# A change to a kernel

A Trainium2 kernel in Tile for eight cores. Each change is traced through the code before it is run; then its result is given, and at the end why.

## The inputs

From the reference program:

~~~python
D_MODEL = 1024
BATCH = 1
SEQ = 512
DEPTH = 2
HEAD_DIM = 64
ROPE_DIMS = HEAD_DIM // 4
ROPE_THETA = 500000.0
Q_BLOCK = 128
CONV_W = 3
CONV_WIDTH = 512
DIFF_HEADS = 4
DIFF_V_DIM = 2 * HEAD_DIM
NSA_HEADS = 8
NSA_GROUPS = 2
NSA_HPG = NSA_HEADS // NSA_GROUPS
CMP_BLOCK = 32
CMP_STRIDE = 16
SEL_BLOCK = 64
SEL_TOPK = 16
N_LOCAL_SEL = 2
WINDOW = 512
PHI_HIDDEN = 128
BRANCH_WIDTH = 512
N_BRANCHES = 3
D_FF = 2816
ALPHA = (2 * DEPTH) ** 0.25
BETA = (8 * DEPTH) ** -0.25
LN_EPS = 1e-5
NEG = -1e30
BIG = 1e30
COL_SIZES = (CONV_WIDTH, CONV_WIDTH, CONV_WIDTH,
             DIFF_HEADS * 2 * HEAD_DIM, DIFF_HEADS * 2 * HEAD_DIM, DIFF_HEADS * DIFF_V_DIM,
             NSA_HEADS * HEAD_DIM, 6 * NSA_GROUPS * HEAD_DIM, N_BRANCHES * NSA_HEADS,
             N_BRANCHES * D_MODEL)
D_IN = sum(COL_SIZES)
SPLIT_POINTS = tuple(int(c) for c in np.cumsum(COL_SIZES)[:-1])
kernel_name = 'hybrid_conv_diffattn_nsa_trunk'
_drawn_inputs = setup_float32
def setup_float32(seed: int = 0) -> dict:
    key = jax.random.key(0)
    k = jax.random.split(key, 20)
    def nrm(kk, shape, scale):
        return jax.random.normal(kk, shape, jnp.float32) * scale
    return {
        'x': nrm(k[0], (BATCH, SEQ, D_MODEL), 1.0),
        'w_in': nrm(k[1], (DEPTH, D_MODEL, D_IN), D_MODEL ** -0.5),
        'conv_a_w': nrm(k[2], (DEPTH, CONV_W, CONV_WIDTH), CONV_W ** -0.5),
        'diff_lambda': nrm(k[3], (DEPTH, 4, HEAD_DIM), 0.1),
        'diff_subln': 1.0 + nrm(k[4], (DEPTH, DIFF_V_DIM), 0.02),
        'nsa_cmp_pos': nrm(k[5], (DEPTH, 2, CMP_BLOCK, HEAD_DIM), 0.1),
        'nsa_phi_w1': nrm(k[6], (DEPTH, 2, CMP_BLOCK * HEAD_DIM, PHI_HIDDEN), (CMP_BLOCK * HEAD_DIM) ** -0.5),
        'nsa_phi_w2': nrm(k[7], (DEPTH, 2, PHI_HIDDEN, HEAD_DIM), PHI_HIDDEN ** -0.5),
        'w_branch': nrm(k[8], (DEPTH, N_BRANCHES, BRANCH_WIDTH, D_MODEL), BRANCH_WIDTH ** -0.5),
        'w_o': nrm(k[9], (DEPTH, D_MODEL, D_MODEL), BETA * D_MODEL ** -0.5),
        'ln1_g': 1.0 + nrm(k[10], (DEPTH, D_MODEL), 0.02),
        'ln1_b': nrm(k[11], (DEPTH, D_MODEL), 0.02),
        'ffn_w_up': nrm(k[12], (DEPTH, D_MODEL, 2 * D_FF), D_MODEL ** -0.5),
        'ffn_conv_w': nrm(k[13], (DEPTH, CONV_W, 2 * D_FF), CONV_W ** -0.5),
        'ffn_conv_b': nrm(k[14], (DEPTH, 2 * D_FF), 0.02),
        'ffn_w_down': nrm(k[15], (DEPTH, D_FF, D_MODEL), BETA * D_FF ** -0.5),
        'ln2_g': 1.0 + nrm(k[16], (DEPTH, D_MODEL), 0.02),
        'ln2_b': nrm(k[17], (DEPTH, D_MODEL), 0.02),
    }
def setup_float32(seed=0):
    import zlib
    import numpy as np
    out = dict(_drawn_inputs(seed))
    spreads = {}
    factors = {'diff_lambda': 6.817, 'diff_subln': 8.0, 'nsa_cmp_pos': 8.0, 'ffn_conv_b': 5.922}
    for name, (base, spread) in spreads.items():
        noise = np.random.default_rng([zlib.crc32(name.encode()), seed]).standard_normal(out[name].shape)
        drawn = base * np.exp(spread * noise) if base else spread * noise
        out[name] = __import__('jax').numpy.asarray(drawn.astype(out[name].dtype))
    for name, factor in factors.items():
        out[name] = (out[name] * factor).astype(out[name].dtype)
    return out
def setup_inputs():
    return {k: jnp.asarray(v).astype(jnp.bfloat16) for k, v in setup_float32(0).items()}
~~~

## The kernel

This version passes the check below. Parts that the changes do not touch are left out, as marked.

~~~python
import math
import ml_dtypes
import numpy as np
import concourse.bass as bass
from concourse import mybir
AF = mybir.ActivationFunctionType
ALU = mybir.AluOpType
AX = mybir.AxisListType
BF = mybir.dt.bfloat16
F32 = mybir.dt.float32
S = 512
D = 1024
DEPTH = 2
DFF = 2816
FC = DFF // 8
ALPHA = (2 * DEPTH) ** 0.25
EPS = 1e-5
NEGM = -1e30
NCMP = 31
ZC = 547
ALL8 = ("core_a", "core_b", "hbm")
DBG = None
def input_shard_spec():
    return {
        "conv_a_w": (None, None, ALL8),
        "w_branch": (None, None, None, ALL8),
        "w_o": (None, None, ALL8),
        "ffn_w_down": (None, ALL8, None),
    }
# ... lines 30 to 68 left out
def kernel(tc, ins, outs):
    nc = tc.nc
    out = outs[0]
    V, A, P, T = nc.vector, nc.scalar, nc.gpsimd, nc.tensor
# ... lines 73 to 84 left out
    NTB, NTP, NTF = tb.shape[1], tp.shape[2], tf.shape[1]
    def dbg(name, ap):
        if DBG is not None:
            DBG(nc, name, ap)
    from contextlib import ExitStack
    with ExitStack() as es:
# ... lines 91 to 96 left out
        def MM():
            return pmm.tile([128, 512], F32, tag="mm", name="mm")
        TT = MM
        cb = cpool.tile([128, NTB], BF, name="cb")
        xt = one.tile([128, 4, D], BF, tag="xt", name="xt")
# ... lines 102 to 105 left out
        cp = cpool.tile([128, NTP], BF, name="cp")
        cf = cpool.tile([128, NTF], F32, name="cf")
# ... lines 108 to 112 left out
        nhalf = cpool.tile([128, 2], F32, name="nhalf")
        V.memset(nhalf[:], -0.5)
        yR = [xpool.tile([128, 8, 384], BF, name=f"yR{h}") for h in range(2)]
        mdh = [xpool.tile([128, 4096], BF, name=f"mdh{h}") for h in range(2)]
# ... lines 117 to 119 left out
        gR = [[xpool.tile([128, 8, 256], BF, name=f"gR{n}{h}") for h in range(2)] for n in range(2)]
        sR = [[xpool.tile([128, 8, 4], F32, name=f"sR{n}{h}") for h in range(2)] for n in range(2)]
        cR = [xpool.tile([128, 8, 192], BF, name=f"cR{h}") for h in range(2)]
# ... lines 123 to 126 left out
        def seg(l, off, wd):
            return w_in[l][:, bass.ds(off, wd)].rearrange("(k p) c -> p k c", p=128)
        def loads(l, s, which, gated):
            def go(dst, src):
                if gated[0]:
                    z = dst
                    while len(z.shape) > 2:
                        z = z[:, 0]
                    V.memset(z[0:1, 0:1], 0.0)
                nc.sync.dma_start(out=dst, in_=src)
            if "wt" in which:
                s.wt = wpool.tile([128, 8, ZC], BF, tag="wt", name=f"wt{l}")
# ... lines 139 to 155 left out
            if "w1" in which:
                s.w1 = wpool.tile([128, 32, 128], BF, tag="w1", name=f"w1_{l}")
                s.w2 = wpool.tile([128, 2, 64], BF, tag="w2", name=f"w2_{l}")
# ... lines 159 to 165 left out
            if "wg" in which:
                s.wg = wpool.tile([128, 8, 384], BF, tag="wg", name=f"wg{l}")
# ... lines 168 to 170 left out
            if "br" in which:
                wac = wpool.tile([128, 8, 128], BF, tag="wac", name=f"wac{l}")
                wb = wpool.tile([128, 4, 128], BF, tag="wb", name=f"wb{l}")
                wo = wpool.tile([128, 8, 128], BF, tag="wo", name=f"wo{l}")
# ... lines 175 to 183 left out
            if "ffn" in which:
                wu = wpool.tile([128, 8, 768], BF, tag="wu", name=f"wu{l}")
                wd_ = wpool.tile([128, 3, D], BF, tag="wd", name=f"wd{l}")
# ... lines 187 to 204 left out
        L = [St() for _ in range(DEPTH)]
# ... lines 206 to 217 left out
        ones_f = cpool.tile([1, 128], F32, name="ones_f")
        V.memset(ones_f[:], 1.0)
        flg = cpool.tile([128, 3], F32, name="flg")
        cch = cpool.tile([128, 3, 4, 16], F32, name="cch")
        sch = cpool.tile([128, 3, 4, 16], F32, name="sch")
# ... lines 223 to 225 left out
        r1 = one.tile([1, 2 * 192], BF, name="r1")
        P.dma_start(out=r1[:], in_=ins["conv_a_w"].rearrange("l j c -> (l j c)").rearrange("(a f) -> a f", a=1))
        posr = one.tile([32, 2, 2, 64], BF, name="posr")
        P.dma_start(out=posr[:], in_=ins["nsa_cmp_pos"].rearrange("l v j d -> j l v d"))
        lr = one.tile([1, 2, 4, 64], BF, name="lr")
        P.dma_start(out=lr[:], in_=ins["diff_lambda"].rearrange("(a l) v d -> a l v d", a=1))
        rows = one.tile([128, 128], BF, name="rows")
# ... lines 233 to 237 left out
        rows2 = one.tile([8, 2, FC], BF, name="rows2")
# ... lines 239 to 245 left out
        gbo = [cpool.tile([2, 2, 128], BF, name=f"gbo{n}") for n in range(2)]
# ... lines 247 to 252 left out
        gbf = cpool.tile([2, D], BF, name="gbf")
# ... lines 254 to 264 left out
        prm = cpool.tile([128, 128], F32, name="prm")
        fpr = cpool.tile([128, 6, 8], F32, name="fpr")
        gbT = cpool.tile([128, 2, 2, 8, 2], BF, name="gbT")
        caw = cpool.tile([128, 2, 3, 64], BF, name="caw")
        nlam = cpool.tile([128, 2], F32, name="nlam")
        slg = cpool.tile([128, 2], F32, name="slg")
        posT = cpool.tile([128, 2, 32], BF, name="posT")
        diag = [cpool.tile([128, 6, 3, 128], BF, name=f"dg{l}") for l in range(2)]
        def own(ln, gb, l):
            i = 64 + 2 * (2 * ln + gb) + l
            return prm[:, i : i + 1]
        gh = cpool.tile([128, 2], F32, name="gh")
        def fconv(l, au, j, t):
            i = 3 * l + j if j < 3 else 6 + l
            return fpr[:, 3 * au + t, i : i + 1]
        nl = one.tile([1, 2], F32, name="nl")
        def params0():
            lp = one.tile([1, 2, 2, 64], F32, name="lp")
            lr4 = lr[:].rearrange("a l (v w) d -> a l v w d", w=2)
            V.tensor_tensor(lp[:], lr4[:, :, :, 0, :], lr4[:, :, :, 1, :], ALU.mult)
            ls = one.tile([1, 2, 2], F32, name="ls")
            V.tensor_reduce(ls[:], lp[:], AX.X, ALU.add)
            A.activation(ls[:], ls[:], AF.Exp)
            V.tensor_tensor(nl[:], ls[:, :, 1], ls[:, :, 0], ALU.subtract)
            for l in range(2):
                li = 0.8 - 0.6 * math.exp(-0.3 * l)
                V.tensor_scalar(nl[:, l : l + 1], nl[:, l : l + 1], -li, None, ALU.add)
        def params1():
            pt = TT()
            T.matmul(pt[:, 0:384], ones_b[0:1, :], r1[:], start=True, stop=True)
            T.matmul(pt[:, 384:386], ones_f[0:1, :], nl[:], start=True, stop=True)
            for l in range(2):
                T.matmul(pt[:, 400 + 32 * l : 432 + 32 * l], posr[:, l].rearrange("j v d -> j (v d)"), ident[0:32, 0:32], start=True, stop=True)
            V.tensor_copy(caw[:], pt[:, 0:384].rearrange("p (l j c) -> p l j c", l=2, j=3))
            V.tensor_copy(nlam[:], pt[:, 384:386])
            V.tensor_copy(posT[:], pt[:, 400:464].rearrange("p (l j) -> p l j", l=2))
        def params2():
            pt = TT()
            T.matmul(pt[:, 0:128], rows[:], ident, start=True, stop=True)
# ... lines 304 to 322 left out
        def make_diag(l):
            for t in range(6):
                for j in range(3):
                    if j == 1:
                        V.tensor_scalar(diag[l][:, t, j, :], ident, fconv(l, t // 3, j, t % 3), None, ALU.mult)
                    else:
                        A.activation(diag[l][:, t, j, :], ident, AF.Copy, scale=fconv(l, t // 3, j, t % 3))
                yield
        pfq = [iter(())]
        def bcast(dst, src, pfn=4, a2a=False):
            sem = cc.sems[semi[0]]
            semi[0] += 1
            if a2a:
                cc.remote_dma_broadcast_einops(dst, src, remote_sem=sem, rearrange="R p S f -> S p R f")
            else:
                cc.remote_dma_broadcast_einops(dst, src, remote_sem=sem, repeat="R p f -> S p R f")
            cc.wait_inc(sem, 16, acquire=[dst])
            for _ in range(pfn):
                next(pfq[0], None)
        class Norm:
            def __init__(self, l, n, h, col=True):
                self.col = col
                st = work.tile([128, 2, 2], F32, tag="st", name="st")
                V.tensor_reduce(st[:].rearrange("p b s -> p (b s)"), sR[n][h][:].rearrange("p r s -> p s r"), AX.X, ALU.add)
                m2 = work.tile([128, 2], F32, tag="m2", name="m2")
                V.tensor_tensor(m2[:], st[:, :, 0], st[:, :, 0], ALU.mult)
                ve = work.tile([128, 2], F32, tag="ve", name="ve")
                V.scalar_tensor_tensor(ve[:], st[:, :, 1], EPS, m2[:], ALU.add, ALU.subtract)
                self.rstd = work.tile([128, 2], F32, tag="rstd", name="rstd", bufs=4)
                P.tensor_tensor(self.rstd[:], ve[:], nhalf[:, 0:2], ALU.pow)
                self.nsb = work.tile([128, 2, 3], BF, tag="nsb", name="nsb", bufs=4)
# ... lines 354 to 356 left out
            def fin(self):
# ... lines 358 to 367 left out
                self.rows = work.tile([2, 256], BF, tag="lnr", name="lnr", bufs=4)
                V.tensor_copy(self.rows[:], pt[0:2, 256:512])
                if self.col:
                    self.bc = work.tile([128, 256], F32, tag="lbc", name="lbc", bufs=4)
                    A.copy(self.bc[:], pt[:, 0:256])
        def gw(dst, w, ln, l, ncol):
# ... lines 374 to 376 left out
            gc = one.tile([128, 9, 2], BF, tag="gc", name="gc")
# ... lines 378 to 386 left out
            for c0 in range(0, nt, 4):
                pt = MM()
                c1 = min(c0 + 4, nt)
                for c in range(c0, c1):
                    n = min(128, ncol - 128 * c)
                    T.matmul(pt[0:2, 128 * (c - c0) : 128 * (c - c0) + n], gc[0:n, c, :], ident[0:n, 0:n], start=True, stop=True)
                m = min(ncol, 128 * c1) - 128 * c0
                V.tensor_copy(dst[:, 128 * c0 : 128 * c0 + m], pt[0:2, 0:m])
            yield
        def resid_send(l, n, h, ps, scale):
            r = work.tile([128, 256], BF, tag="r", name="r")
            rg = work.tile([128, 256], BF, tag="rg", name="rg", bufs=4)
            sq = work.tile([128, 256], BF, tag="sq", name="sq")
            if (l, n, h) == (DEPTH - 1, 1, 1):
                A.activation(r[:], ps, AF.Copy, scale=scale)
                V.tensor_scalar(rg[:], r[:], own(n, 0, l), None, ALU.mult)
                bcast(gR[n][h][:], rg[:], 0)
                A.activation(sq[:], r[:], AF.Square)
            else:
                A.activation(rg[:], ps, AF.Copy, scale=own(n, 0, l) if n else gh[:, l : l + 1])
                bcast(gR[n][h][:], rg[:], 0)
                A.activation(r[:], ps, AF.Copy, scale=scale)
                A.activation(sq[:], ps, AF.Square, scale=scale)
            def send():
                pt = TT()
                for b in range(2):
                    T.matmul(pt[:, 2 * b : 2 * b + 1], r[:, 128 * b : 128 * b + 128], ones_b[:, 0:1], start=True, stop=True)
                    T.matmul(pt[:, 2 * b + 1 : 2 * b + 2], sq[:, 128 * b : 128 * b + 128], ones_b[:, 0:1], start=True, stop=True)
                ss = work.tile([128, 4], F32, tag="ss4", name="ss4", bufs=4)
                V.tensor_scalar(ss[:], pt[:, 0:4], 1.0 / D, None, ALU.mult)
                bcast(sR[n][h][:], ss[:], (4 + 2 * h) if n else 6 * (1 - h))
            return rg, send
        evi = [0]
        def evac(dst, src, sc=None):
            evi[0] += 1
            if evi[0] % 2:
                if sc is None:
                    V.tensor_copy(dst, src)
                else:
                    V.tensor_scalar(dst, src, sc, None, ALU.mult)
            else:
                A.activation(dst, src, AF.Copy, scale=1.0 if sc is None else sc)
        def layer_tiles(l):
            s = L[l]
            s.vsw = one.tile([128, 4, 2, 65], BF, tag="vsw", name="vsw")
            s.vd = one.tile([128, 4, 129], BF, tag="vd", name="vd")
            s.zc = one.tile([128, 4, 195], BF, tag="zc", name="zc")
            P.memset(s.vsw[:, :, :, 64:65], 1.0)
            P.memset(s.vd[:, :, 128:129], 1.0)
            s.kdT = one.tile([128, 512], BF, tag="kdT", name="kdT")
            s.qdT = one.tile([128, 256], BF, tag="qdT", name="qdT")
            s.kswT = one.tile([128, 512], BF, tag="kswT", name="kswT")
            s.nqT = one.tile([128, 512], BF, tag="nqT", name="nqT")
            s.kcvT = one.tile([128, 512], BF, tag="kcvT", name="kcvT")
            s.yt = one.tile([128, 4, 128], BF, tag="yt", name="yt")
            s.up = one.tile([128, 4, 3, 64], BF, tag="up", name="up")
            s.ng = one.tile([128, 4, 3], F32, tag="ng", name="ng")
            s.tg = one.tile([128, 3, 512], BF, tag="tg", name="tg")
            s.oc = one.tile([128, 4, 64], F32, tag="oc", name="oc")
            s.hb = one.tile([128, 2], F32, tag="hb", name="hb")
            s.hg = one.tile([128, 2, NCMP], BF, tag="hg", name="hg")
            s.kcc = one.tile([64, NCMP], BF, tag="kcc", name="kcc")
            s.xa = work.tile([128, 512], BF, tag="xa", name="xa")
            s.nin = [None, None]
            s.zs = [None, None]
            s.nmid = [None, None]
            s.rg1 = [None, None]
            s.rg2 = [None, None]
        def ffn_tiles(l):
            s = L[l]
            s.hbuf = one.tile([128, 6, 514], BF, tag="xt", name="hbuf")
            P.memset(s.hbuf[:, :, 0:2], 0.0)
            s.xb = work.tile([128, 512], BF, tag="xa", name="xb")
            s.gbu = one.tile([2, 768], BF, tag="gbu", name="gbu")
            return gw(s.gbu, s.ffn[0], 0, l, 768)
        def fold_in(l):
            s = L[l]
            s.gbz = one.tile([2, ZC], BF, name="gbz")
            s.gbg = one.tile([2, 384], BF, name="gbg")
            yield from gw(s.gbz, s.wt, 1, l - 1, ZC)
            yield from gw(s.gbg, s.wg, 1, l - 1, 384)
        def ropes():
            for i in range(3):
                cb4, sb4 = (t[:, i].rearrange("p (h u) d -> p h u d", h=2) for t in (cch, sch))
                V.tensor_scalar(cb4, c6[:, :, 0:2], -1.0, flg[:, i : i + 1], ALU.add, ALU.mult)
                V.tensor_scalar(sb4, s6[:, :, 0:2], flg[:, i : i + 1], None, ALU.mult)
            V.tensor_scalar(cch[:], cch[:], 1.0, None, ALU.add)
        def Z(l, h):
            s = L[l]
            xh = gR[1][h]
            zc = s.zc
            zs = work.tile([128, 960], BF, tag="zs", name="zs")
            s.zs[h] = zs
            zch = zs[:, 0:192].rearrange("p (u d b) -> p u b d", u=3, b=2)
            znv = zs[:, 192:704]
            def mm(pt, b, c0=0, c1=352, k0=0, k1=8):
                for k in range(k0, k1):
                    T.matmul(
                        pt[:, c0:c1], xh[:, k, 128 * b : 128 * b + 128], s.wt[:, k, c0:c1],
                        start=(k == 0 and c0 == 0), stop=(k == 7 and l == 0), skip_group_check=(l == 0),
                    )
            def mc(pt, b, k0=0, k1=8):
                for k in range(k0, k1):
                    T.matmul(
                        pt[:, 256 * b : 256 * b + 195], xh[:, k, 128 * b : 128 * b + 128], s.wt[:, k, 352:547],
                        start=(k == 0 and b == 0), stop=(k == 7 and l == 0), skip_group_check=True,
                    )
            def ln(o, b, c0, c1):
                if l > 0:
                    T.matmul(o, s.nin[h].rows[:, 128 * b : 128 * b + 128], s.gbz[:, c0:c1], start=False, stop=True, skip_group_check=c0 > 0)
                    return s.nin[h].rstd[:, b : b + 1]
                return None
            def close(pt, b):
                sc = ln(pt[:, 0:352], b, 0, 352)
                def ev(dst, src):
                    if b == 0:
                        V.tensor_scalar(dst, src, 1.0 if sc is None else sc, None, ALU.mult)
                    else:
                        A.activation(dst, src, AF.Copy, scale=1.0 if sc is None else sc)
                ev(zch[:, :, b, :], pt[:, 0:96].rearrange("p (u d) -> p u d", u=3))
                ev(zs[:, 320 + 128 * b : 448 + 128 * b], pt[:, 160:288])
                ev(
                    zs[:, 192:].rearrange("p (t c d) -> p t c d", t=2, d=64)[:, :, b],
                    pt[:, 96:480].rearrange("p (t c d) -> p t c d", t=2, d=64)[:, :, 0],
                )
            def rope(z, c, sn, n):
                ta = work.tile([128, 6, 16], F32, tag="ropa", name="ropa", bufs=1).rearrange(n, b=2)
                tb2 = work.tile([128, 6, 16], F32, tag="ropb", name="ropb", bufs=1).rearrange(n, b=2)
                V.tensor_tensor(ta, z[..., 0:16], c, ALU.mult)
                V.tensor_tensor(tb2[..., 0:8], z[..., 8:16], sn[..., 0:8], ALU.mult)
                V.tensor_tensor(tb2[..., 8:16], z[..., 0:8], sn[..., 8:16], ALU.mult)
                V.tensor_tensor(z[..., 0:16], ta, tb2, ALU.add)
            if l > 0 and h == 0:
                s.nin[h] = Norm(l - 1, 1, h)
            p0, p1 = MM(), MM()
            if l + h == 0:
                mm(p0, 0, 0, 160)
                mm(p1, 1, 0, 160)
                mm(p0, 0, 160, 352)
            else:
                mm(p0, 0)
            if l == 0:
                close(p0, 0)
            elif h == 1:
                s.nin[h] = Norm(l - 1, 1, h)
            yield
            if l + h == 0:
                mm(p1, 1, 160, 352)
            elif l == 0:
                mm(p1, 1)
            else:
                mm(p1, 1, k1=4)
                s.nin[h].fin()
                mm(p1, 1, k0=4)
                close(p0, 0)
                close(p1, 1)
            if l == 0:
                close(p1, 1)
            yield
            pc = MM()
            mc(pc, 0)
            bs = slice(2 * h, 2 * h + 2)
            rope(zch, cch[:, :, bs], sch[:, :, bs], "p (u b) d -> p u b d")
            bcast(cR[h][:], zs[:, 0:192], 0)
            rope(zs[:, 192:576].rearrange("p (a b d) -> p a b d", a=3, b=2), *(w[:, h].rearrange("p (a b) d -> p a b d", b=2) for w in (c6, s6)), "p (a b) d -> p a b d")
            bcast(hR[h], zs[:, 320:704], (4 + 2 * h) * (l == 0))
            nq = zs[:, 192:320].rearrange("p (b d) -> p b d", b=2)
            V.tensor_copy(zs[:, 704:960].rearrange("p (b r d) -> p b r d", b=2, r=2), nq.unsqueeze(2).broadcast_to([128, 2, 2, 64]))
            yield
            mc(pc, 1)
            for b in range(2):
                sc = ln(pc[:, 256 * b : 256 * b + 195], b, 352, 547)
            for b in range(2):
                sc = None if l == 0 else s.nin[h].rstd[:, b : b + 1]
                A.activation(zc[:, 2 * h + b, :], pc[:, 256 * b : 256 * b + 195], AF.Copy, scale=1.0 if sc is None else sc)
            yield
        def ZT(l, h):
            s = L[l]
            vsw, vd = s.vsw, s.vd
            hs = slice(256 * h, 256 * h + 256)
            cf_ = cR[h][:].rearrange("p r f -> p (r f)")
            hf_ = hR[h].rearrange("p r f -> p (r f)")
            def gt(b, i):
                return cf_[:, bass.DynSlice(pid_t // 4 * 768 + (256 * i + b), 128, step=2)]
            def ht(b, q):
                return hf_[:, bass.ds(pid_t // 2 * 768 + (384 * q + 128 * b), 128)]
            p0, p1 = MM(), MM()
            for b in range(2):
                T.matmul(p0[:, 128 * b : 128 * b + 128], gt(b, 0), ident, start=True, stop=True)
            V.tensor_copy(s.kcvT[:, hs], p0[:, 0:256])
            for b in range(2):
                T.matmul(p1[:, 128 * b : 128 * b + 128], s.zs[h][:, 704 + 128 * b : 832 + 128 * b], ident, start=True, stop=True)
            for b in range(2):
                T.matmul(p1[:, 256 + 128 * b : 384 + 128 * b], gt(b, 1), ident, start=True, stop=True)
            A.copy(s.nqT[:, hs], p1[:, 0:256])
            A.copy(s.kswT[:, hs], p1[:, 256:512])
            yield
            p2, p3 = MM(), MM()
            for b in range(2):
                T.matmul(p2[:, 64 * b : 64 * b + 64], ht(b, 0), sel, start=True, stop=True)
            for b in range(2):
                T.matmul(p3[:, 128 * b : 128 * b + 128], ht(b, 1), ident, start=True, stop=True)
            V.tensor_copy(s.qdT[:, 128 * h : 128 * h + 128], p2[:, 0:128])
            A.copy(s.kdT[:, hs], p3[:, 0:256])
            V.tensor_copy(
                vsw[:, 2 * h : 2 * h + 2, :, 0:64],
                cf_[:, bass.ds(pid_v // 4 * 768 + 512, 256)].rearrange("p (w d b) -> p b w d", w=2, b=2),
            )
            hv = hf_[:, bass.ds(pid_v // 2 * 768, 768)].rearrange("p (q f) -> p q f", q=2)[:, :, 256:384]
            V.tensor_copy(vd[:, 2 * h : 2 * h + 2, 0:128].rearrange("p b (q d) -> p b q d", q=2), hv.rearrange("p q (b d) -> p b q d", b=2))
            yield
        def XA(l, h):
            s = L[l]
            hs = slice(256 * h, 256 * h + 256)
            pt = MM()
            if l == 0:
                for b in range(2):
                    T.matmul(pt[:, 128 * b : 128 * b + 128], xt[:, 2 * h + b, bass.ds(pid_t * 128, 128)], ident, start=True, stop=True)
                A.activation(s.xa[:, hs], pt[:, 0:256], AF.Copy, scale=2.0 * ALPHA)
            else:
                T.matmul(pt[:, 0:256], ident, L[l - 1].rg2[h][:], start=True, stop=False)
                T.matmul(pt[:, 0:256], gbo[1][:, l - 1, :], s.nin[h].rows[:], start=False, stop=True)
                V.scalar_tensor_tensor(s.xa[:, hs], pt[:, 0:256], 2.0 * ALPHA, s.nin[h].bc[:], ALU.mult, ALU.mult)
        def CONV(l, h):
            s = L[l]
            zc, up = s.zc, s.up
            uu = work.tile([128, 2, 64], BF, tag="uu", name="uu")
            V.tensor_tensor(uu[:], zc[:, 2 * h : 2 * h + 2, 64:128], zc[:, 2 * h : 2 * h + 2, 128:192], ALU.mult)
            for b in range(2):
                V.tensor_tensor(
                    up[:, 2 * h + b], uu[:, b].unsqueeze(1).broadcast_to([128, 3, 64]), caw[:, l], ALU.mult
                )
            yield
            pt = MM()
            for b in range(2):
                B = 2 * h + b
                po = pt[:, 64 * b : 64 * b + 64]
                T.matmul(po, ident, up[:, B, 2, :], start=True, stop=False)
                T.matmul(po, sh1, up[:, B, 1, :], start=False, stop=False)
                if B > 0:
                    T.matmul(po, cr1, up[:, B - 1, 1, :], start=False, stop=False)
                    T.matmul(po, cr2, up[:, B - 1, 0, :], start=False, stop=False)
                T.matmul(po, sh2, up[:, B, 0, :], start=False, stop=True)
            V.tensor_tensor(
                s.yt[:, 2 * h : 2 * h + 2, 0:64],
                pt[:, 0:128].rearrange("p (b c) -> p b c", b=2),
                zc[:, 2 * h : 2 * h + 2, 0:64],
                ALU.mult,
            )
            ngh = s.ng[:, 2 * h : 2 * h + 2]
            A.activation(ngh, zc[:, 2 * h : 2 * h + 2, 192:195], AF.Tanh, scale=0.5)
            V.tensor_scalar(ngh, ngh, 0.5, 0.5, ALU.mult, ALU.add)
        def CMP(l, h):
            s = L[l]
            n0, n1 = (0, 15) if h == 0 else (15, NCMP)
            nn = n1 - n0
            B0 = 2 * h
            ph = [TT(), TT()]
            for j in range(32):
                for kv in range(2):
                    sl = slice(64 * kv, 64 * kv + 64)
                    T.matmul(ph[kv][:, 0:nn], s.w1[sl, j, :], s.kcvT[sl, j + 16 * n0 : j + 16 * (n1 - 1) + 1 : 16], start=(j == 0), stop=(j == 31))
            if h == 0:
                for kv in range(2):
                    sl = slice(64 * kv, 64 * kv + 64)
                    for j in range(32):
                        T.matmul(ph[kv][:, 32:33], s.w1[sl, j, :], posT[sl, l, j : j + 1], start=(j == 0), stop=(j == 31))
                for kv in range(2):
                    V.tensor_copy(s.hb[:, kv : kv + 1], ph[kv][:, 32:33])
            for kv in range(2):
                A.activation(s.hg[:, kv, n0:n1], ph[kv][:, 0:nn], AF.Gelu, bias=s.hb[:, kv : kv + 1])
            yield
            vcc = work.tile([NCMP, 65], BF, tag="vcc", name="vcc")
            V.memset(vcc[:, 64:65], 1.0)
            pt = TT()
            T.matmul(pt[0:64, 0:nn], s.w2[:, 0, :], s.hg[:, 0, n0:n1], start=True, stop=True)
            T.matmul(pt[0:n1, 64:128], s.hg[:, 1, 0:n1], s.w2[:, 1, :], start=True, stop=True)
            V.tensor_copy(s.kcc[:, n0:n1], pt[0:64, 0:nn])
            V.tensor_copy(vcc[0:n1, 0:64], pt[0:n1, 64:128])
            yield
            pt = TT()
            p4 = pt[:, 0 : 2 * n1].rearrange("p (b n) -> p b n", b=2)
            for b in range(2):
                B = B0 + b
                T.matmul(p4[:, b, :], s.nqT[0:64, 128 * B : 128 * B + 128], s.kcc[:, 0:n1], start=True, stop=False)
                T.matmul(p4[:, b, :], ident, cmpm[:, B, 0:n1], start=False, stop=True)
            mx = work.tile([128, 2], F32, tag="cmx", name="cmx")
            V.tensor_reduce(mx[:], p4, AX.X, ALU.max)
            sc_ = work.tile([128, 2, NCMP], F32, tag="csc", name="csc")
            V.tensor_tensor(sc_[:, :, 0:n1], p4, mx[:].unsqueeze(2).broadcast_to([128, 2, n1]), ALU.subtract)
            pc = work.tile([128, 2, NCMP], BF, tag="cpc", name="cpc")
            A.activation(pc[:, :, 0:n1], sc_[:, :, 0:n1], AF.Exp, scale=0.125)
            yield
            pt = TT()
            for b in range(2):
                T.matmul(pt[0:n1, 128 * b : 128 * b + 128], pc[:, b, 0:n1], ident, start=True, stop=True)
            pcT = work.tile([NCMP, 256], BF, tag="pcT", name="pcT")
            A.copy(pcT[0:n1], pt[0:n1, 0:256])
            yield
            pt = TT()
            po4 = pt[:, 0:130].rearrange("p (b n) -> p b n", b=2)
            for b in range(2):
                T.matmul(po4[:, b, :], pcT[0:n1, 128 * b : 128 * b + 128], vcc[0:n1], start=True, stop=True)
            rc = work.tile([128, 2], F32, tag="crc", name="crc")
            V.reciprocal(rc[:], po4[:, :, 64])
            V.tensor_tensor(rc[:], rc[:], cval[:, B0 : B0 + 2], ALU.mult)
            V.tensor_tensor(rc[:], rc[:], s.ng[:, B0 : B0 + 2, 0], ALU.mult)
            V.tensor_tensor(s.oc[:, B0 : B0 + 2], po4[:, :, 0:64], rc[:].unsqueeze(2).broadcast_to([128, 2, 64]), ALU.mult)
            yield
        def ATT(l, h):
            s = L[l]
            ys = work.tile([128, 384], BF, tag="ys", name="ys")
            units = [(0, 2 * h), (0, 2 * h + 1), (1, 0)]
            def par_(u):
                kind, B = u
                if kind == 0:
                    return s.nqT, slice(128 * B, 128 * B + 128), s.kswT, B + 1
                return s.qdT, slice(128 * h, 128 * h + 128), s.kdT, 2 * (h + 1)
            def S_(u):
                qT, qs, kT, nkb = par_(u)
                nk = 128 * nkb
                s2 = [MM(), MM()]
                for w in range(2):
                    sl = slice(64 * w, 64 * w + 64)
                    T.matmul(s2[w][:, 0:nk], qT[sl, qs], kT[sl, 0:nk], start=True, stop=True)
                mk, mn = (cmask, 128) if u[0] == 0 else (mpar, 256)
                for w in range(2):
                    T.matmul(s2[w][:, nk - mn : nk], ident, mk, start=False, stop=True, skip_group_check=True)
                nm = work.tile([128, 2], BF, tag="nm", name="nm", bufs=3)
                for w in range(2):
                    V.tensor_reduce(nm[:, w : w + 1], s2[w][:, 0:nk], AX.X, ALU.max, negate=True)
                return nm
            def ST_(u, nm):
# ... lines 720 to 738 left out
                pT = work.tile([128, 2, 512], BF, tag="pT", name="pT")
# ... lines 740 to 742 left out
            def AV_(u, pT):
# ... lines 744 to 753 left out
                cs = work.tile([128, 2], F32, tag="cs", name="cs")
                V.reciprocal(cs[:], po2[:, :, dv - 1])
                if u[0] == 0:
                    B = u[1]
                    V.tensor_tensor(cs[:], cs[:], s.ng[:, B, 1:3], ALU.mult)
                    t1 = work.tile([128, 64], F32, tag="t1", name="t1")
# ... lines 760 to 763 left out
                t1 = work.tile([128, 128], F32, tag="t1d", name="t1d")
                V.tensor_scalar(t1[:], po2[:, 1, 0:128], cs[:, 1:2], None, ALU.mult)
                od = work.tile([128, 128], F32, tag="od", name="od")
                V.scalar_tensor_tensor(od[:], po2[:, 0, 0:128], cs[:, 0:1], t1[:], ALU.mult, ALU.add)
                sq = work.tile([128, 128], F32, tag="sqd", name="sqd")
                ssd = work.tile([128, 1], F32, tag="ssd", name="ssd")
                A.activation(sq[:], od[:], AF.Square, accum_out=ssd[:])
                return od, ssd
            def RMS(od, ssd):
                V.tensor_scalar(ssd[:], ssd[:], 1.0 / 128, EPS, ALU.mult, ALU.add)
                P.tensor_tensor(ssd[:], ssd[:], nhalf[:, 0:1], ALU.pow)
                ob = work.tile([128, 128], BF, tag="ob", name="ob")
                V.tensor_scalar(ob[:], od[:], ssd[:], None, ALU.mult)
                return ob
            def OUT(u, ob):
                pt = TT()
                if u[0] == 0:
                    b = u[1] - 2 * h
                    T.matmul(pt[:, 0:128], s.yt[:, u[1], :], ident, start=True, stop=True)
                    evac(ys[:, 128 * b : 128 * b + 128], pt[:, 0:128])
                else:
                    T.matmul(pt[:, 0:128], ob[:], ident, start=True, stop=True)
                    V.tensor_scalar(ys[:, 256:384], pt[:, 0:128], slg[:, l : l + 1], None, ALU.mult)
# ... lines 787 to 808 left out
        def G(l, h):
            s = L[l]
            xh = gR[1][h]
            gs = slice(256 * h, 256 * h + 256)
            for g0, ng in ((0, 2), (2, 1)):
                pt = MM()
                for g in range(ng):
                    for k in range(8):
                        T.matmul(
                            pt[:, 256 * g : 256 * g + 256], s.wg[:, k, 128 * (g0 + g) : 128 * (g0 + g) + 128], xh[:, k, :],
                            start=(k == 0 and g == 0), stop=(k == 7 and l == 0), skip_group_check=True,
                        )
                    if l > 0:
                        T.matmul(
                            pt[:, 256 * g : 256 * g + 256], s.gbg[:, 128 * (g0 + g) : 128 * (g0 + g) + 128], s.nin[h].rows[:],
                            start=False, stop=True, skip_group_check=True,
                        )
                    if g + 1 < ng:
                        yield
                p2 = pt[:, 0 : 256 * ng].rearrange("p (g f) -> p g f", g=ng)
                tt = s.tg[:, g0 : g0 + ng, gs]
                if l > 0:
                    V.tensor_tensor(tt, p2, s.nin[h].bc[:].unsqueeze(1).broadcast_to([128, ng, 256]), ALU.mult)
                    A.activation(tt, tt, AF.Tanh, scale=0.5)
                else:
                    A.activation(tt, p2, AF.Tanh, scale=0.5)
                yield
        def BR(l, h):
# ... lines 837 to 851 left out
            for g, pp in ((0, pa), (2, pcx), (1, pb)):
                m = work.tile([128, 256], BF, tag=f"m{g}", name=f"m{g}")
# ... lines 854 to 857 left out
            mo = work.tile([128, 256], BF, tag="mo", name="mo")
# ... lines 859 to 862 left out
        def stats():
            while late:
                late.pop(0)()
        def WO(l, h):
            s = L[l]
            pt = MM()
            T.matmul(pt[:, 0:256], ident, s.xa[:, 256 * h : 256 * h + 256], start=True, stop=False)
            for r in range(8):
                T.matmul(pt[:, 0:256], s.br[2][:, r, :], mR[h][:, r, :], start=False, stop=(r == 7))
            s.rg1[h], send = resid_send(l, 0, h, pt[:, 0:256], 0.5)
            dbg(f"rg1{l}{h}", s.rg1[h][:])
            late.append(send)
        def FFN(l, h):
            s = L[l]
            wu, wd = s.ffn
            hbuf = s.hbuf
            hs = slice(256 * h, 256 * h + 256)
            xh = gR[0][h]
            ff = work.tile([128, 3, 256], BF, tag="ff", name="ff")
            ga = work.tile([128, 3, 256], BF, tag="ga", name="ga")
            def uo(t, q0=0, q1=2, pt=None):
                pt = pt or MM()
                for q in range(q0, q1):
                    for k in range(8):
                        c = 384 * q + 128 * t
                        T.matmul(
                            pt[:, 256 * q : 256 * q + 256], wu[:, k, c : c + 128], xh[:, k, :],
                            start=(k == 0 and q == 0), stop=False, skip_group_check=True,
                        )
                return pt
            def uc(pt, t):
                nrm = s.nmid[h]
                for q in range(2):
                    c = 384 * q + 128 * t
                    T.matmul(pt[:, 256 * q : 256 * q + 256], s.gbu[:, c : c + 128], nrm.rows[:], start=False, stop=True, skip_group_check=True)
                V.tensor_tensor(
                    hbuf[:, t : t + 4 : 3, 2 + 256 * h : 258 + 256 * h], pt[:].rearrange("p (q f) -> p q f", q=2),
                    nrm.bc[:].unsqueeze(1).broadcast_to([128, 2, 256]), ALU.mult,
                )
            def cv(t):
                pt = MM()
                for q in range(2):
                    for j in range(3):
                        T.matmul(
                            pt[:, 256 * q : 256 * q + 256], diag[l][:, 3 * q + t, j, :], hbuf[:, 3 * q + t, 256 * h + j : 256 * h + j + 256],
                            start=(j == 0), stop=(j == 2),
                        )
                A.activation(ga[:, t, :], pt[:, 0:256], AF.Gelu, bias=fconv(l, 0, 3, t))
                V.scalar_tensor_tensor(ff[:, t, :], pt[:, 256:512], fconv(l, 1, 3, t), ga[:, t, :], ALU.add, ALU.mult)
            p = []
            for t in range(3):
                if t == 2:
                    p.append(uo(t, 0, 1))
                    s.nmid[h].fin()
                    uo(t, 1, 2, p[2])
                    break
                p.append(uo(t))
                if t == 0:
                    s.nmid[h] = Norm(l, 0, h)
                yield
            for t in range(3):
                uc(p[t], t)
            yield
            pt = TT()
            T.matmul(pt[:, 0:256], ident, s.rg1[h][:], start=True, stop=False)
            T.matmul(pt[:, 0:256], gbo[0][:, l, :], s.nmid[h].rows[:], start=False, stop=True)
            V.scalar_tensor_tensor(s.xb[:, hs], pt[:, 0:256], ALPHA, s.nmid[h].bc[:], ALU.mult, ALU.mult)
            for t in range(3):
                cv(t)
                yield
            ds = work.tile([128, 8, 256], BF, tag="ds", name="ds")
            pts = []
            def dn(i, t):
                kt = 128 if t < 2 else 96
                for q in range(2):
                    c = 128 * (2 * i + q)
                    T.matmul(
                        pts[i][:, 256 * q : 256 * q + 256], wd[0:kt, t, c : c + 128], ff[0:kt, t, :],
                        start=(t == 0 and q == 0), stop=(t == 2), skip_group_check=True,
                    )
            for i in range(4):
                pts.append(MM())
                dn(i, 0)
                dn(i, 1)
                if i == 1:
                    yield
            yield
            for i in range(4):
                dn(i, 2)
                evac(ds[:, 2 * i : 2 * i + 2, :], pts[i][:].rearrange("p (q f) -> p q f", q=2))
            bcast(dR[h], ds[:], 6, a2a=True)
            dbg(f"ds{l}{h}", ds[:])
            dbg(f"xb{l}{h}", s.xb[:, hs])
            yield
        def RED(l, h):
            s = L[l]
            pt = MM()
            T.matmul(pt[:, 0:256], ident, s.xb[:, 256 * h : 256 * h + 256], start=True, stop=False)
            for r in range(8):
                T.matmul(pt[:, 0:256], ident, dR[h][:, r, :], start=False, stop=(r == 7))
            s.rg2[h], send = resid_send(l, 1, h, pt[:, 0:256], 1.0)
            dbg(f"rg2{l}{h}", s.rg2[h][:])
            late.append(send)
        def FIN(h):
            xh = gR[1][h]
            pts = []
            for i in range(4):
                b, c = divmod(i, 2)
                pt = MM()
                for k in range(4):
                    T.matmul(
                        pt[:, 128 * k : 128 * k + 128], xh[:, 4 * c + k, 128 * b : 128 * b + 128], ident,
                        start=(k == 0), stop=True, skip_group_check=True,
                    )
                pts.append(pt)
                if i == 0:
                    nrm = Norm(DEPTH - 1, 1, h, col=False)
                    yield
            nrm.fin()
            yield
            for b in range(2):
                ob = work.tile([128, D], BF, tag="fin", name="fin")
                for c in range(2):
                    pt = pts[2 * b + c]
                    T.matmul(pt[:], nrm.rows[:, 128 * b : 128 * b + 128], gbf[:, 512 * c : 512 * c + 512], start=False, stop=True, skip_group_check=True)
                    cs = slice(512 * c, 512 * c + 512)
                    B = 2 * h + b
                    dst = out[0, 128 * B : 128 * B + 128, cs]
                    if c:
                        V.tensor_scalar(ob[:, cs], pt[:], nrm.rstd[:, b : b + 1], None, ALU.mult)
                        nc.sync.dma_start(out=dst, in_=ob[:, cs])
                    else:
                        A.activation(ob[:, cs], pt[:], AF.Copy, scale=nrm.rstd[:, b : b + 1])
                        nc.scalar.dma_start(out=dst, in_=ob[:, cs])
            yield
        from itertools import chain
        def once(f):
            f()
            yield
        def seq(*parts):
            return chain.from_iterable(once(p) if callable(p) else p for p in parts)
        def drain(*parts):
            for _ in seq(*parts):
                pass
        def weave(dense, sparse, n=1):
            for _ in dense:
                for _ in range(n):
                    next(sparse, None)
        def both(dense, other, n=1):
            for _ in dense:
                for _ in range(n):
                    next(other, None)
                yield
        def at(dense, events):
            todo = list(events)
            for i, _ in enumerate(dense):
                for e in [e for e in todo if e[0] == i + 1]:
                    todo.remove(e)
                    e[1]()
                yield
            for e in todo:
                e[1]()
        M = mybir.EngineType
        es.enter_context(tc.manual_schedule(engines={M.PE, M.Activation, M.DVE, M.Pool}))
        def sparse(l, h):
            c, a = CMP(l, h), ATT(l, h)
            cv_ = CONV(l, h)
            next(cv_)
            yield
            for step in (c, cv_), (a,), (c, a), (c,), (a,), (c,), (c,), (a,), (a,), (a,):
                for g in step:
                    next(g, None)
                yield
        def rr(a, b, stop=False):
            while True:
                n = 0
                for g in (a, b):
                    try:
                        next(g)
                    except StopIteration:
                        if stop and g is a:
                            return
                        continue
                    n += 1
                    yield
                if not n:
                    return
        fold = iter(())
        for l in range(DEPTH):
            last = l + 1 == DEPTH
            layer_tiles(l)
            sa, sb = sparse(l, 0), sparse(l, 1)
            if l == 0:
                late0[0] = True
                pfq[0] = chain(first, loads(0, L[0], ("wg", "br"), late0), loads(0, L[0], ("ffn",), late0))
                params0()
                ropes()
                drain(at(Z(0, 0), [(3, params1)]))
                XA(0, 0)
                drain(at(Z(0, 1), [(3, params2)]))
                XA(0, 1)
                dg = make_diag(0)
                g0, g1 = both(G(0, 0), dg), both(G(0, 1), dg)
                za, zb = ZT(0, 0), ZT(0, 1)
                next(za)
                next(sa)
                next(sa)
                drain(za)
                next(sa)
                next(sa)
                next(zb)
                next(sa)
                drain(zb)
            else:
                drain(at(Z(l, 0), [(1, lambda: drain(fold)), (3, lambda: RED(l - 1, 1)), (4, stats)]))
                XA(l, 0)
                g0, g1 = G(l, 0), G(l, 1)
                za, zb = ZT(l, 0), ZT(l, 1)
                next(g0)
                next(za)
                next(sa)
                next(g0)
                next(sa)
                drain(za)
                next(sa)
                drain(g0)
                drain(pfq[0])
                weave(Z(l, 1), sa)
                XA(l, 1)
                next(g1)
                next(sa)
                next(zb)
                next(g1)
                drain(zb)
            drain(pfq[0])
            fill = chain(g0, g1) if l == 0 else iter(())
            for i, _ in enumerate(rr(sa, sb, True)):
                if i % 2:
                    next(fill, None)
            drain(g0)
            nl_ = l + 1
            pfq[0] = iter(()) if last else chain(
                loads(nl_, L[nl_], ("wt", "wg", "w1", "br"), [True])
            )
            fg = ffn_tiles(l)
            next(g1, None)
            next(sb, None)
            BR(l, 0)
            next(fg)
            next(sb, None)
            next(g1, None)
            next(sb, None)
            next(fg, None)
            WO(l, 0)
            drain(fg, g1)
            if l == 0:
                drain(dg)
            next(sb, None)
            stats()
            next(sb, None)
            dg = iter(()) if last else make_diag(1)
            weave(at(FFN(l, 0), [(3, lambda: BR(l, 1)), (7, lambda: WO(l, 1)), (8, stats)]), sb, 2)
            drain(sb)
            fold = iter(()) if last else seq(dg, fold_in(l + 1))
            weave(at(FFN(l, 1), [(3, lambda: RED(l, 0)), (4, stats)]), fold, 1)
            if not last:
                pfq[0] = chain(pfq[0], loads(nl_, L[nl_], ("ffn",), [True]))
        f0 = FIN(0)
        next(f0)
        next(f0)
        RED(DEPTH - 1, 1)
        stats()
        drain(f0)
        drain(FIN(1))
~~~

## The check

Each version is built for the chip and then run in the instruction-level simulator with its race detector on. The run must end, and the outputs must be finite and agree with the reference within bounds. A version can fail by a data race, a semaphore race, a deadlock, NaN or inf, wrong values, a read of memory that it has not written, or a refusal by the build. The simulator fills memory that was never written with NaN and refuses most reads of bytes that still belong to an earlier tile. Tile gives a tile its slot at its first write; tiles of one tag take their slots in the order in which the code first writes them, while other ready work may be reordered; a deadlock over slots is found when the kernel is built. The race detector takes semaphore waits and drains, with what follows from them, as order. Queue order serves between TensorE's matmuls and transposes, except in the row-tile case below; on another engine it does not order a compute instruction's write after an earlier compute instruction's read, whatever the distance. It also counts as data races, when nothing orders them, two engines on one PSUM bank and 32-partition quadrant, reads included; two matmuls from different row tiles of one tiling mode into one bank and quadrant; and two Pool instructions in which different Q7 cores both read or both write the same 16 partitions, the cores being counted from each operand's start partition. A wait on an engine's compute instruction covers its earlier compute instructions. Most reads of SBUF or PSUM bytes last written under another tensor's name are refused, padding included.

## Change 1, to the kernel above

~~~diff
--- before.py
+++ after.py
@@ -544,7 +544,8 @@
                 close(p1, 1)
             yield
             pc = MM()
-            mc(pc, 0)
+            if l > 0:
+                mc(pc, 0)
             bs = slice(2 * h, 2 * h + 2)
             rope(zch, cch[:, :, bs], sch[:, :, bs], "p (u b) d -> p u b d")
             bcast(cR[h][:], zs[:, 0:192], 0)
@@ -553,6 +554,8 @@
             nq = zs[:, 192:320].rearrange("p (b d) -> p b d", b=2)
             V.tensor_copy(zs[:, 704:960].rearrange("p (b r d) -> p b r d", b=2, r=2), nq.unsqueeze(2).broadcast_to([128, 2, 2, 64]))
             yield
+            if l == 0:
+                mc(pc, 0)
             mc(pc, 1)
             for b in range(2):
                 sc = ln(pc[:, 256 * b : 256 * b + 195], b, 352, 547)
@@ -1029,7 +1032,11 @@
             cv_ = CONV(l, h)
             next(cv_)
             yield
-            for step in (c, cv_), (a,), (c, a), (c,), (a,), (c,), (c,), (a,), (a,), (a,):
+            if l + h == 0:
+                order = (cv_, a), (a,), (c, a), (c,), (c,), (c,), (c,), (a,), (a,), (a,)
+            else:
+                order = (c, cv_), (a,), (c, a), (c,), (a,), (c,), (c,), (a,), (a,), (a,)
+            for step in order:
                 for g in step:
                     next(g, None)
                 yield
@@ -1057,17 +1064,22 @@
                 pfq[0] = chain(first, loads(0, L[0], ("wg", "br"), late0), loads(0, L[0], ("ffn",), late0))
                 params0()
                 ropes()
-                drain(at(Z(0, 0), [(3, params1)]))
+                ya, yb = Z(0, 0), Z(0, 1)
+                for _ in range(3):
+                    next(ya)
+                params1()
+                next(yb)
+                drain(ya)
                 XA(0, 0)
-                drain(at(Z(0, 1), [(3, params2)]))
+                drain(at(yb, [(2, params2)]))
                 XA(0, 1)
                 dg = make_diag(0)
                 g0, g1 = both(G(0, 0), dg), both(G(0, 1), dg)
                 za, zb = ZT(0, 0), ZT(0, 1)
                 next(za)
                 next(sa)
+                drain(za)
                 next(sa)
-                drain(za)
                 next(sa)
                 next(sa)
                 next(zb)
~~~

### Trace

1. The diff, hunk by hunk.
   - Z, step 3: `mc(pc, 0)` is limited to `l > 0`. It touches PSUM tile `pc` (tag "mm"), columns 0:195.
   - Z, step 4: for `l == 0`, `mc(pc, 0)` now runs just before `mc(pc, 1)`.
   - `sparse`: for l + h == 0, a new `order` of CMP (c), CONV (cv_) and ATT (a) steps.
   - Layer 0 start: `ya` takes three steps, then `params1`, `yb`'s first step, the rest of `ya`, `XA(0, 0)`, then `at(yb, [(2, params2)])`.
   - Layer 0: `drain(za)` moves ahead of `sa`'s second step.

2. `pc`. At l = 0, step 3 calls `pc = MM()` and writes nothing, so no slot is taken there. Step 4 issues `mc(pc, 0)` with `start=(k == 0 and b == 0)`, clearing that bank's bits on its first matmul. `mc(pc, 1)` has start False and writes columns 256:451, whose bits are clear, so its k=0 overwrites and k=1..7 add. The PSUM page of the Trainium skill states exactly this rule for clear bits. Is anything read before its write? The only readers are the two `A.activation(zc[:, 2 * h + b, :], pc[...])`, after both. `ln` does nothing at l = 0. For l = 1 the call stays in step 3.

3. Is any b skipped or doubled? At l=0,h=0: b=0 once, b=1 once. At l=0,h=1 the same. At l=1: b=0 in step 3, b=1 in step 4. Each covers k=0..7.

4. Generator counts. Z yields four times. `ya` after three `next` calls stands past rope and the two bcasts; `params1` then runs, which is where `at(..., [(3, params1)])` put it. `drain(ya)` finishes step 4. `yb` takes one step, so inside `at` its second yield is i=0 and its third i=1; event 2 fires at i+1=2, after Z's third step, as event 3 did before. `params2` is neither lost nor moved within Z(0,1).

5. Does `yb`'s first step now read something not yet loaded? It reads `gR[1][1]` and `s.wt`. The loads still left at that point are issued through `pfq`, advanced by `bcast`. `ya`'s step 3 issues `bcast(hR[h], ..., (4 + 2 * h) * (l == 0))`, four advances, before `next(yb)`. The part that moved behind it, `ya`'s step 4, contains no bcast, and neither does XA. So `pfq` stands at the same position at that read as before the change. The semaphore order is likewise cR0, hR0, cR1, hR1.

6. Slots around the interleave. Tag "mm" first writes now go: ya p0, p1, params1's pt, yb p0, ya pc, XA pt, yb p1. Could PE block on a bank whose release lies behind it? yb p0 is read by `close(p0, 0)` in the same step; pc by ACT right after. At most pc and a tile or two are open; nothing waits on a later PE instruction. Tag "zs": ya's tile is first written at its step 1, yb's after it. Both must live until ZT (`s.zs[h]`), so two slots are already required by the old order. `ropa`/`ropb` with bufs=1: ya's rope is finished in program order before yb's, which comes in yb's third step. `zc` writes from ya and yb hit rows 2h+b, disjoint.

7. The sparse order by hand, h=0. Old c turns: steps 1,3,4,6,7; a turns: 2,3,5,8,9,10. New c turns: 3,4,5,6,7; a turns: 1,2,3,8,9,10. Five and six both times, `cv_` once in step 1. Nothing is dropped; CMP has five yields. The ten steps plus the first yield give eleven yields both ways, so `rr` pacing is unchanged.

8. Does a's first turn run before its operands? S_ for h=0 reads `nqT`, `kswT` (written by ZT's first part) and, for unit (1,0), `qdT`, `kdT` (second part). Calls are now za, sa1, drain(za), sa2: ZT(0,0) is complete before sa2, the first with an a turn. `kT[sl, 0:nk]` has nk at most 256, all inside h=0's columns, so Z and ZT of h=1 are not needed. `vsw`, `vd` for h=0 also come from that drain. ATT's turn boundaries, ST_ and part of AV_ are left out; no guess is made.

9. `s.ng` is read in AV_ (`s.ng[:, B, 1:3]`) and in CMP's last turn. CONV writes it in its second turn, and `(cv_, a)` puts cv_ first. So the write precedes every reader. `params1` and `params2` ran earlier, covering `caw`, `posT`, `nlam`, `slg`.

10. `s.oc` is written by c's fifth turn, step 7 in both orders. In the old order a's third turn (step 5) already preceded it, so the first three a turns cannot use it without having failed before; turns four to six stay at steps 8 to 10. CMP's own chain, `hg`, `kcc`, `vcc`, `pcT`, stays in order; `kcvT` for h=0 comes from `next(za)`, before c's first turn at sa4.

11. Tags between `sa` and `sb`. `sb` starts after sa6. Its c turns are at sb2 and later, and a turns from sb3, after sa8. a's first three turns of h=0 still precede all of sb's a turns, and turns four to six still fall at sa9 to sa11, so "nm", "pT" and "ys" are written in the old relative order. c's fourth and fifth turns keep sa7 and sa8. CMP's printed PSUM tiles are written and read within one turn, so none stays open across a's turns. S_'s tiles are consumed by `V.tensor_reduce` before it returns.

12. Pool. The printed Pool instruction in ATT, `P.tensor_tensor(ssd...)`, starts at partition 0 on 128 partitions; the layer's memsets do too. Core ranges match, so an earlier turn creates no cross-core pair. PSUM banks of tiles live at the same time stay distinct, and Tile orders same-bank engines.

13. Weighing: arithmetic is unchanged, every moved read has its writer earlier in program order, and no new operand shape arises. The riskiest new access is a's first turn at sa2 on `qdT`/`kdT`; the `drain(za)` placed before it closes that. Hidden ATT turns leave a small doubt. The forecast is a pass.

Verdict before the run: it passes the check (chance of passing: 88 in 100).

### Result

The version passed the check.

## Why change 1 passed

A near version read memory that it had not written, or went out of bounds:

~~~text
concourse.bass_interp.WorkerFailure: Worker process crashed during simulation: 1 (exit code 1), 2 (exit code 1), 3 (exit code 1), 4 (exit code 1), 5 (exit code 1), 6 (exit code 1), 7 (exit code 1), 8 (exit code 1)
Worker 1 raised RuntimeError: Attempt to read data for sbuf tensor qdT_277 (id: 55) accessed memory that's uninitialized
(The other workers' errors are in this exception's `raised`, and on stderr.)
~~~

From that version to this one:

~~~diff
--- before.py
+++ after.py
@@ -1079,6 +1079,6 @@
                 next(za)
                 next(sa)
+                drain(za)
                 next(sa)
-                drain(za)
                 next(sa)
                 next(sa)
~~~

The weakest spot is the new `order` for l + h == 0. Its first entry, `(cv_, a)`, puts attention's first turn into the second `next(sa)`; the old tuple began `(c, cv_)`, so attention first ran in the third. For unit `(1, 0)`, `par_` returns `s.qdT` and `s.kdT`. Only the second part of `ZT(0, 0)` writes the columns of those that h = 0 reads, by `V.tensor_copy(s.qdT[...], p2[:, 0:128])` and `A.copy(s.kdT[:, hs], p3[:, 0:256])`. The first `next(za)` stops short of them.

The line that keeps this right is `drain(za)`, now standing after the first `next(sa)` and ahead of the second. The near version had it one `next(sa)` later, so the read was issued before its writer. Tile tracks dependencies on accesses already traced and cannot order a read behind a write that comes later in the code. The message names that read: `qdT_277` "accessed memory that's uninitialized". Since the second attention turn already followed the drain there, the read must sit in the first turn, although the body of `ATT` is left out.

In the kernel before the change, the late drain was harmless because the second `next(sa)` ran only `c` and `cv_`. The deciding rule, no read of unwritten bytes, comes from the check and the message.

On a chip. No chip run of this version is shown, and a pass in the simulator leaves that open.

The trace in hindsight. The forecast was right. Step 8 decided it: it listed `za, sa1, drain(za), sa2` and tied `qdT` and `kdT` to the second part of `ZT`. Recounting the turns (five of `c`, six of `a` in both orders), the eleven yields, the four advances of `pfq` and `sb` starting after `sa6` gives the same numbers. Steps 8, 10 and 11 rested on the left-out turns of `ATT`, `ST_` and `AV_`. The near version's message settles that the first turn reads `qdT`; the pass settles, for the simulator, that the earlier attention turns meet no unwritten operand and no slot deadlock.

To carry over. When a reordered generator schedule moves a consumer's first turn earlier, list the producer generator's parts that write each operand and check that the `next` or `drain` issuing them stands before that turn in the code.
